# A change to a kernel

A Trainium2 kernel in raw Bass. Each change is traced through the code before it is run; then its result is given, and at the end why.

## The inputs

From the reference program:

~~~python
D_MODEL = 1024
BATCH = 1
SEQ = 256
DEPTH = 2
GRID_W = 64
CTX_LEN = 256
RMS_EPS = 1e-6
ROPE_BASE = 10000.0
FNET_GROUPS = 4
FNET_GROUP_DIM = 64
FNET_WIDTH = FNET_GROUPS * FNET_GROUP_DIM
NA_HEADS = 12
NA_HEAD_DIM = 64
NA_WIDTH = NA_HEADS * NA_HEAD_DIM
NA_KH = 8
NA_KW = 16
NA_KEYW = 2 * NA_KW
NA_NCB = GRID_W // NA_KW
AB_IN = FNET_WIDTH + 3 * NA_WIDTH
AB_OUT = FNET_WIDTH + NA_WIDTH
RET_HEADS = 4
RET_DK = D_MODEL // RET_HEADS
RET_DV = 2 * RET_DK
RET_QK = RET_HEADS * RET_DK
RET_V = RET_HEADS * RET_DV
RET_IN = 2 * RET_QK + 2 * RET_V
RET_CHUNK = 128
N_EXPERTS = 16
N_GROUPS = 4
EXPERTS_PER_GROUP = N_EXPERTS // N_GROUPS
TOP_K = 2
D_EXPERT = D_MODEL // 2
DEPTH_2 = 1
EPS = 1e-6
ATTN_GROUPS = ((128, 1), (512, 4), (2048, 16))
N_GROUPS_2 = 3
HEADS_PER_GROUP = 8
HEAD_DIM = 64
ATTN_WIDTH = HEADS_PER_GROUP * HEAD_DIM
N_ATTN_HEADS = N_GROUPS_2 * HEADS_PER_GROUP
ATTN_QKV_COLS = N_GROUPS_2 * 3 * ATTN_WIDTH
NUM_BUCKETS = 32
REL_MAX_DISTANCE = 1024
def setup_inputs(seed=0):
    out = dict(first_inputs(seed))
    for name, value in second_inputs(seed + 1).items():
        if name != "x":
            out[name + "_2"] = value
    return out
def setup_inputs(seed=0):
    import zlib
    import numpy as np
    out = dict(_drawn_inputs(seed))
    spreads = {}
    factors = {'na_rpb': 8.0,
     'norm_w_2': 3.946,
     'q_norm_w_2': 8.0,
     'k_norm_w_2': 8.0,
     'rel_bias_2': 3.478,
     'lb_fwd_2': 3.077,
     'lb_bwd_2': 3.207,
     'hg_norm_w_2': 8.0}
    for name, (base, spread) in spreads.items():
        noise = np.random.default_rng([zlib.crc32(name.encode()), seed]).standard_normal(out[name].shape)
        drawn = base * np.exp(spread * noise) if base else spread * noise
        out[name] = jnp.asarray(drawn.astype(out[name].dtype))
    for name, factor in factors.items():
        out[name] = (out[name] * factor).astype(out[name].dtype)
    return out
~~~

## The kernel

This version passes the check below. Parts that the changes do not touch are left out, as marked.

~~~python
from contextlib import ExitStack
import numpy as np
import concourse.bass as bass
from concourse import mybir
F32 = mybir.dt.float32
ALU = mybir.AluOpType
ACT = mybir.ActivationFunctionType
AX = mybir.AxisListType
P = 128
D = 1024
KT = D // P
SEQ = 256
T = 2 * SEQ
CTX, LAT = slice(0, SEQ), slice(SEQ, T)
SLOTS = 3
BLK = 4096
BIG = 1e30
EPS = 1e-6
GRID_W = 64
ROWS = SEQ // GRID_W
NA_H = 12
NA_KH, NA_KW = 8, 16
RPB_W = 2 * NA_KW - 1
RPB_HEAD = (2 * NA_KH - 1) * RPB_W
HD = 64
RET_H = 4
EXPERTS = 16
AT_H = 8
AT_G = 3
GROUPS = ((128, 1), (512, 4), (2048, 16))
BUCKETS = 32
HG = 8
CH = 32
NCH = SEQ // CH
B_ADA = 0
B_MIX = B_ADA + 24
B_MIXO = B_MIX + 5
B_MOE0 = B_MIXO + 2
B_RET = B_MOE0 + 48
B_RETO = B_RET + 12
B_MOE1 = B_RETO + 4
B_Z1 = B_MOE1 + 48
B_IB = B_Z1 + 12
B_Z2 = B_IB + 2
B_V2 = B_Z2 + 7
B_PA = B_V2 + 3
B_PB = B_PA + 1
B_WO = B_PB + 2
N_BLK = B_WO + 2
def columns(*parts):
    at, out = 0, {}
    for name, n in parts:
        out[name] = slice(at, at + n)
        at += n
    return out, at
CST, CST_N = columns(("ident", P), ("ones", P), ("ones64", P), ("flip", P), ("flip64", P), ("tie", 16))
CA, CA_N = columns(("dft64", 2 * P), ("cos", 2 * SEQ), ("msin", 2 * SEQ), ("keep8", GRID_W), ("shut8", GRID_W))
CB, CB_N = columns(("rcos", SEQ), ("rsin", SEQ), ("ctx_f", 2 * SEQ), ("ctx_b", 2 * SEQ), ("lat_f", 2 * SEQ),
                   ("lat_b", 2 * SEQ), ("twice", 2 * SEQ))
CC, CC_N = columns(("runs", SEQ), ("mask_f", P), ("mask_b", P), ("onehot", 511), ("shut8", 511))
SM, SM_N = columns(("c2", 2 * KT), ("ada_b", 96), ("norm_g", 4 * KT), ("final_g", KT), ("norm_w2", KT),
# ... lines 62 to 69 left out
def constants():
    f = np.float32
    i128 = np.arange(P)
    cst = np.zeros((P, CST_N), f)
# ... lines 74 to 76 left out
    cst[:, CST["ones64"]] = same64
    cst[:, CST["flip"]] = np.eye(P)[::-1]
    cst[:, CST["flip64"]] = same64 * (i128[:, None] % HD + i128[None] % HD == HD - 1)
    cst[:, CST["tie"]] = (np.arange(4)[None, :] < np.arange(4)[:, None]).reshape(1, 16)
    ca = np.zeros((P, CA_N), f)
    w64 = 2 * np.pi * np.outer(np.arange(64), np.arange(64)) / 64
    same = (i128[:, None] // 64 == i128[None] // 64)
    ca[:, CA["dft64"]] = np.concatenate([np.tile(np.cos(w64), (2, 2)) * same, np.tile(np.sin(w64), (2, 2)) * same], 1)
# ... lines 85 to 116 left out
    sel = np.zeros((EXPERTS, EXPERTS, P), f)
    sel[np.arange(EXPERTS), np.arange(EXPERTS)] = 1
    return dict(cst=cst, ca=ca, cb=cb, cc=cc, sel=sel.reshape(EXPERTS, EXPERTS * P))
def build(nc, w_all, h0, smalls, rpb, cst_d, ca_d, cb_d, cc_d, sel_d, toep_d, out_d, dbg=None):
    ctx = ExitStack()
    with ctx:
        def sb(name, cols):
            return ctx.enter_context(nc.sbuf_tensor(name, [P, cols], F32))
        def sem(name):
            return ctx.enter_context(nc.semaphore(name))
        ps = ctx.enter_context(nc.psum_tensor("ps", [P, 8, 512], F32))
        ring = sb("ring", SLOTS * BLK)
        hT = sb("hT", KT * T)[:, :].rearrange("p (k t) -> p k t", k=KT)
        XT = sb("XT", KT * T)[:, :].rearrange("p (k t) -> p k t", k=KT)
        cst = sb("cst", CST_N)
        sm = sb("sm", SM_N)
        c2s = sb("c2s", 2 * KT)
        modc = sb("modc", 2 * 96)[:, :].rearrange("p (l m s) -> p l m s", l=2, s=2)
# ... lines 135 to 138 left out
        tick = ctx.enter_context(nc.sbuf_tensor("tick", [P, 32], mybir.dt.bfloat16))
        arena = sb("arena", 30400)
        def area(at, cols):
            assert at + cols <= 30400
            return arena[:, at:at + cols]
        ident = cst[:, CST["ident"]]
        ones = cst[:, CST["ones"]]
        ones64 = cst[:, CST["ones64"]]
        flip, flip64 = cst[:, CST["flip"]], cst[:, CST["flip64"]]
# ... lines 148 to 158 left out
        silu_b = area(12288, 1024).rearrange("p (b t) -> p b t", b=2)
        gated = area(13312, 1024).rearrange("p (b t) -> p b t", b=2)
        hid = area(14336, 2048).rearrange("p (m t) -> p m t", m=4)
        sel = area(16384, 2048).rearrange("p (e m) -> p e m", e=EXPERTS)
        rt = area(18432, 1024)
        gateT = area(19456, 512)
        qR = area(0, 2048).rearrange("p (h ab t) -> p h ab t", h=4, ab=2)
        kR = area(2048, 4096).rearrange("p (h ab t) -> p h ab t", h=4, ab=2)
        vR = area(6144, 8192).rearrange("p (t c) -> p t c", t=4)
        gR = area(14336, 4096).rearrange("p (m t) -> p m t", m=16)
# ... lines 169 to 197 left out
        probsT2 = area(0, 768).rearrange("p (k q) -> p k q", k=6)
        ir2 = area(768, 1024).rearrange("p (b t) -> p b t", b=2)
        stat2 = area(1792, 64)
        ld_cst, ld_sm, ld_h, ld_rpb, ld_ca, ld_cb, ld_cc, ld_sel = map(sem, (
            "ld_cst", "ld_sm", "ld_h", "ld_rpb", "ld_ca", "ld_cb", "ld_cc", "ld_sel"))
        ld_bias2 = [sem(f"ld_bias2{j}") for j in range(2)]
        w_full = [sem(f"w_full{j}") for j in range(SLOTS)]
# ... lines 205 to 207 left out
        res_done = sem("res_done")
        dve_step, act_step = sem("dve_step"), sem("act_step")
# ... lines 210 to 215 left out
        rt_mm, rt_sig, gate_ready, gT_mm, gT_ev, gb_mm, gb_ev = map(sem, (
            "rt_mm", "rt_sig", "gate_ready", "gT_mm", "gT_ev", "gb_mm", "gb_ev"))
        up1, up3, silu_rdy, gated_rdy, hid_rdy, dn_mm, dn_free = map(sem, (
            "up1", "up3", "silu_rdy", "gated_rdy", "hid_rdy", "dn_mm", "dn_free"))
        rp_mm, rp_ev, rope_done, lg_ready, dk_arg, dk_exp, dk_rdy, rs_mm, rs_rdy, ro_mm, ro_ev, rn_mm, rn_std, rn_rdy = \
            map(sem, ("rp_mm", "rp_ev", "rope_done", "lg_ready", "dk_arg", "dk_exp", "dk_rdy", "rs_mm", "rs_rdy",
                      "ro_mm", "ro_ev", "rn_mm", "rn_std", "rn_rdy"))
        y_mm, y_ev = sem("y_mm"), sem("y_ev")
# ... lines 224 to 234 left out
        def slot(n, pattern=None, **kw):
            s = ring[:, (n % SLOTS) * BLK:(n % SLOTS + 1) * BLK]
            return s.rearrange(pattern, **kw) if pattern else s
        NORM_COLS = [(0, T), (0, T), (0, T), (SEQ, T), (SEQ, T), (SEQ, T)]
        NA_UNITS = [(seg, h, q) for seg in (1, 0) for h in range(NA_H) for q in range(2)]
        AT_UNITS = [(h, q) for h in range(AT_H) for q in range(2)]
        def na_q(seg, q):
            return slice(seg * SEQ + q * P, seg * SEQ + (q + 1) * P)
        def half(h):
            return slice(HD * (h % 2), HD * (h % 2) + HD)
        block = ctx.enter_context(nc.Block())
        @block.sync
        def _(sp):
            sp.dma_start(sm[:, :], smalls).then_inc(ld_sm, 16)
            for j in range(SLOTS):
                sp.dma_start(slot(j), w_all[j]).then_inc(w_full[j], 16)
                if j == 0:
                    sp.dma_start(cst[:, :], cst_d).then_inc(ld_cst, 16)
                    sp.dma_start(hT, h0).then_inc(ld_h, 16)
            with sp.Fori(0, (N_BLK - SLOTS) // SLOTS) as i:
                for j in range(SLOTS):
                    sp.wait_ge(w_free, i * SLOTS + j + 1)
                    sp.dma_start(slot(j), w_all[i * SLOTS + SLOTS + j]).then_inc(w_full[j], 16)
            for n in range(N_BLK - (N_BLK - SLOTS) % SLOTS, N_BLK):
                sp.wait_ge(w_free, n - SLOTS + 1)
                sp.dma_start(slot(n), w_all[n]).then_inc(w_full[n % SLOTS], 16)
            sp.wait_ge(yo_ev, KT)
            sp.dma_start(out_d, XT[:, :, LAT]).then_inc(out_done, 16)
            sp.wait_ge(out_done, 16)
        @block.gpsimd
        def _(pool):
            pool.dma_start(ca, ca_d).then_inc(ld_ca, 16)
            for layer in range(2):
                pool.wait_ge(res_done, 2 * layer + 1)
                pool.dma_start(sel[0:EXPERTS], sel_d).then_inc(ld_sel, 16)
                pool.wait_ge(res_done, 2 * layer + 2)
                if layer == 0:
                    pool.dma_start(cb, cb_d).then_inc(ld_cb, 16)
            pool.dma_start(cc, cc_d).then_inc(ld_cc, 16)
            pool.wait_ge(tz_rdy, 1)
            pool.dma_start(toep_d, toep[0:24, :]).then_inc(tz_st, 16)
            pool.wait_ge(tz_st, 16)
            pool.wait_ge(hg_done, HG)
            for h in range(AT_H):
                if h >= 2:
                    pool.wait_ge(at_s, 2 * (h - 1))
                for q in range(2):
                    pool.dma_start(bias2[:, h % 2, q], bass.AP(
                        tensor=toep_d.tensor, offset=h * 512 + P - P * q,
                        ap=[[1, P], [AT_H * 512, AT_G], [1, SEQ]])).then_inc(ld_bias2[h % 2], 16)
        @block.tensor
        def _(pe):
            def arrive(n):
                pe.wait_ge(w_full[n % SLOTS], 16 * (n // SLOTS + 1))
            def chain(out, pairs):
                for i, (a, b) in enumerate(pairs):
                    last = nc.tensor.matmul(out, a, b, start=(i == 0), stop=(i == len(pairs) - 1))
                return last
            def release():
                nc.tensor.matmul(ps[0:32, 7, 0:2], tick[:, 0:32], tick[:, 0:2], start=True, stop=True).then_inc(w_free, 1)
            def norm(i):
                a, b = NORM_COLS[i]
                for k in range(KT):
                    pe.wait_ge(nm_sq, KT * i + k + 1)
                    last = nc.tensor.matmul(ps[:, 7, 0:b - a], ones, XT[:, k, a:b], start=(k == 0), stop=(k == KT - 1))
                last.then_inc(nm_ms, 1)
            def router(layer):
                tts = range(4) if layer == 0 else range(2)
                t0 = 0 if layer == 0 else SEQ
                w = sm[:, SM["router_w"]].rearrange("p (k e) -> p k e", k=KT)
                for tt in tts:
                    last = chain(ps[:, 0, tt * 16:tt * 16 + 16],
                                 [(XT[:, k, t0 + tt * P:t0 + (tt + 1) * P], w[:, k]) for k in range(KT)])
                last.then_inc(rt_mm, 1)
                pe.wait_ge(gate_ready, layer + 1)
                for tt in tts:
                    last = nc.tensor.matmul(ps[0:16, 1, tt * P:(tt + 1) * P], rt[:, tt * 16:tt * 16 + 16], ident,
                                            start=True, stop=True)
                last.then_inc(gT_mm, 1)
                pe.wait_ge(gT_ev, layer + 1)
                pe.wait_ge(ld_sel, 16 * (layer + 1))
                n = len(tts) * P
                for e in range(EXPERTS):
                    if e >= 4:
                        pe.wait_ge(gb_ev, EXPERTS * layer + e - 3)
                    nc.tensor.matmul(ps[:, 2 + e % 4, 0:n], sel[0:EXPERTS, e], gateT[0:EXPERTS, 0:n],
                                     start=True, stop=True).then_inc(gb_mm, 1)
                pe.wait_ge(gb_ev, EXPERTS * (layer + 1))
            def experts(layer):
                base = B_MOE0 if layer == 0 else B_MOE1
                t0, n = (0, T) if layer == 0 else (SEQ, SEQ)
                pe.sem_inc(hid_rdy, 2)
# ... lines 327 to 331 left out
                def arrive_e(e, n):
                    pe.wait_ge(w_full[n % SLOTS], e * 16 + 16 * (n // SLOTS + 1))
# ... lines 334 to 441 left out
            norm(1)
            pe.wait_ge(nm_x, 2 * KT)
            router(0)
            experts(0)
            norm(2)
            pe.wait_ge(nm_x, 3 * KT)
            unit = 0
# ... lines 449 to 494 left out
            norm(3)
            pe.wait_ge(nm_x, 4 * KT)
            router(1)
            experts(1)
            norm(4)
            norm(5)
            pe.wait_ge(nm_tmp, 6 * KT)
# ... lines 502 to 642 left out
        def _(act):
            def norm_in(i):
                a, b = NORM_COLS[i]
                if i == 0:
                    act.wait_ge(ld_h, 16)
                elif i < 5:
                    act.wait_ge(res_done, i)
                else:
                    act.wait_ge(nm_tmp, 5 * KT)
                for k in range(KT):
                    nc.scalar.activation(XT[:, k, a:b], hT[:, k, a:b], ACT.Square).then_inc(nm_sq, 1)
                act.wait_ge(nm_ms, i + 1)
                nc.scalar.activation(inv_rms[:, 0:b - a], ps[:, 7, 0:b - a], ACT.Sqrt, bias=eps_col, scale=1.0 / D).then_inc(nm_std, 1)
            def norm_out(i):
                a, b = NORM_COLS[i]
                act.wait_ge(mod_ready, i // 2 + 1)
                for k in range(KT):
                    act.wait_ge(nm_tmp, KT * i + k + 1)
                    for seg in range(a // SEQ, 2):
                        part = XT[:, k, seg * SEQ:(seg + 1) * SEQ]
                        last = nc.scalar.activation(part, part, ACT.Identity, scale=gains[:, i, k, seg:seg + 1],
                                                    bias=modc[:, i // 2, 24 * (i % 2) + k, seg:seg + 1])
                    last.then_inc(nm_x, 1)
            def router(layer):
                nt = 4 if layer == 0 else 2
                act.wait_ge(rt_mm, layer + 1)
                nc.scalar.activation(rt[:, 64:64 + 16 * nt], ps[:, 0, 0:16 * nt], ACT.Sigmoid).then_inc(rt_sig, 1)
                act.wait_ge(gT_mm, layer + 1)
                nc.scalar.activation(gateT[0:EXPERTS, 0:nt * P], ps[0:EXPERTS, 1, 0:nt * P], ACT.Copy).then_inc(gT_ev, 1)
                for e in range(EXPERTS):
                    act.wait_ge(gb_mm, EXPERTS * layer + e + 1)
                    nc.scalar.activation(Gt[:, e, 0:nt * P], ps[:, 2 + e % 4, 0:nt * P], ACT.Copy).then_inc(gb_ev, 1)
            def experts(layer):
                n = T if layer == 0 else SEQ
                with act.Fori(0, EXPERTS) as e:
                    for m in range(4):
                        act.wait_ge(up1, e * 4 + (4 * EXPERTS * layer + m + 1))
                        nc.scalar.activation(silu_b[:, m % 2, 0:n], ps[:, 2 * (m % 2), 0:n], ACT.Silu).then_inc(silu_rdy, 1)
            for r in range(ROWS):
# ... lines 682 to 707 left out
            for i in range(len(NA_UNITS) + 2):
# ... lines 709 to 723 left out
                if i >= 2:
# ... lines 725 to 727 left out
                    nc.scalar.activation(XT[half(h), 2 + h // 2, na_q(seg, q)], ps[half(h), 5 + u % 2, 0:P],
                                         ACT.Copy).then_inc(na_ev, 1)
            norm_in(1)
            norm_out(1)
            router(0)
            experts(0)
            norm_in(2)
            norm_out(2)
            nc.scalar.activation(dec_t[:, 0:8], sm[:, SM["decay"]], ACT.Exp).then_inc(lg_ready, 1)
# ... lines 737 to 771 left out
            norm_in(3)
            norm_out(3)
            router(1)
            experts(1)
            norm_in(4)
            norm_in(5)
            act.wait_ge(lb_s, 1)
# ... lines 779 to 839 left out
        def _(dve):
            steps = [0]
            def link(ins):
                steps[0] += 1
                ins.then_inc(dve_step, 1)
                dve.wait_ge(dve_step, steps[0])
            def norm(i):
                a, b = NORM_COLS[i]
                r = inv_rms[:, 0:b - a]
                dve.wait_ge(nm_std, i + 1)
                link(nc.vector.reciprocal(r, r))
                for k in range(KT):
                    if i < 4:
                        nc.vector.tensor_tensor(XT[:, k, a:b], hT[:, k, a:b], r, ALU.mult).then_inc(nm_tmp, 1)
                    else:
                        g = sm[:, SM["final_g" if i == 4 else "norm_w2"]][:, k:k + 1]
                        nc.vector.scalar_tensor_tensor((hT if i == 4 else XT)[:, k, a:b], hT[:, k, a:b], g, r,
                                                       ALU.mult, ALU.mult).then_inc(nm_tmp, 1)
            def rank(src, out, q):
                bj = src.unsqueeze(2).broadcast_to([P, q, 4, 4])
                bi = src.unsqueeze(3).broadcast_to([P, q, 4, 4])
                gt = rt[:, 192:192 + 16 * q].rearrange("p (q i j) -> p q i j", q=q, i=4)
                eq = rt[:, 448:448 + 16 * q].rearrange("p (q i j) -> p q i j", q=q, i=4)
                tie = cst[:, CST["tie"]].unsqueeze(1).broadcast_to([P, q, 16])
                nc.vector.tensor_tensor(gt, bj, bi, ALU.is_gt)
                link(nc.vector.tensor_tensor(eq, bj, bi, ALU.is_equal))
                eqf = rt[:, 448:448 + 16 * q].rearrange("p (q x) -> p q x", q=q)
                link(nc.vector.tensor_tensor(eqf, eqf, tie, ALU.mult))
                link(nc.vector.tensor_tensor(eqf, eqf, rt[:, 192:192 + 16 * q].rearrange("p (q x) -> p q x", q=q), ALU.add))
                link(nc.vector.tensor_reduce(out, eq, AX.X, ALU.add))
            def router(layer):
                nt = 4 if layer == 0 else 2
                q = 4 * nt
                scores = rt[:, 64:64 + 16 * nt]
                biased = rt[:, 128:128 + 16 * nt]
                rk = rt[:, 704:704 + 4 * q]
                gs, grk, den = rt[:, 768:768 + q], rt[:, 800:800 + q], rt[:, 832:832 + nt]
                val = rt[:, 896:896 + 4 * q]
                v3 = lambda x: x.rearrange("p (q j) -> p q j", j=4)
                dve.wait_ge(rt_sig, layer + 1)
                link(nc.vector.tensor_tensor(biased.rearrange("p (t e) -> p t e", t=nt), scores.rearrange("p (t e) -> p t e", t=nt),
                                             sm[:, SM["router_b"]].unsqueeze(1).broadcast_to([P, nt, 16]), ALU.add))
                rank(v3(biased), v3(rk), q)
                link(nc.vector.tensor_scalar(rk, rk, 1.5, None, ALU.is_lt))
                link(nc.vector.tensor_tensor(val, rk, biased, ALU.mult))
                link(nc.vector.tensor_reduce(gs, v3(val), AX.X, ALU.add))
                rank(v3(gs), v3(grk), nt)
                link(nc.vector.tensor_scalar(grk, grk, 0.5, None, ALU.is_lt))
                link(nc.vector.tensor_tensor(v3(rk), v3(rk), grk.unsqueeze(2).broadcast_to([P, q, 4]), ALU.mult))
                link(nc.vector.tensor_tensor(val, rk, scores, ALU.mult))
                link(nc.vector.tensor_reduce(den, val.rearrange("p (t e) -> p t e", t=nt), AX.X, ALU.add))
                link(nc.vector.reciprocal(den, den))
                nc.vector.tensor_tensor(rt[:, 0:16 * nt].rearrange("p (t e) -> p t e", t=nt), val.rearrange("p (t e) -> p t e", t=nt),
                                        den.unsqueeze(2).broadcast_to([P, nt, 16]), ALU.mult).then_inc(gate_ready, 1)
            def experts(layer):
                t0, n = (0, T) if layer == 0 else (SEQ, SEQ)
                u0, d0 = 4 * EXPERTS * layer, 8 * EXPERTS * layer
                dc = (8 * EXPERTS + 2) * layer + 2
                for k in range(KT):
                    last = nc.vector.memset(acc[:, k, 0:n], 0.0)
                link(last)
                dve.wait_ge(gb_ev, EXPERTS * (layer + 1))
                with dve.Fori(0, EXPERTS) as e:
                    for m in range(4):
                        dve.wait_ge(up3, e * 4 + (u0 + m + 1))
                        nc.vector.tensor_tensor(gated[:, m % 2, 0:n], ps[:, 2 * (m % 2) + 1, 0:n],
                                                Gt[:, bass.ds(e, 1), 0:n].rearrange("p e t -> p (e t)"), ALU.mult).then_inc(gated_rdy, 1)
                        dve.wait_ge(gated_rdy, e * 4 + (u0 + m + 1))
                        dve.wait_ge(silu_rdy, e * 4 + (u0 + m + 1))
                        nc.vector.tensor_tensor(hid[:, m, 0:n], gated[:, m % 2, 0:n], silu_b[:, m % 2, 0:n],
                                                ALU.mult).then_inc(hid_rdy, 1)
                    for m in range(8):
                        dve.wait_ge(dn_mm, e * 8 + (d0 + m + 1))
                        nc.vector.tensor_tensor(acc[:, m, 0:n], acc[:, m, 0:n], ps[:, 4 + m % 2, 0:n], ALU.add).then_inc(dn_free, 1)
                dve.wait_ge(dn_free, dc + 8 * EXPERTS)
                for m in range(KT):
                    for seg in range(t0 // SEQ, 2):
                        part = hT[:, m, seg * SEQ:(seg + 1) * SEQ]
                        last = nc.vector.scalar_tensor_tensor(part, acc[:, m, seg * SEQ - t0:(seg + 1) * SEQ - t0],
                                                              modc[:, layer, 40 + m, seg:seg + 1], part, ALU.mult, ALU.add)
                last.then_inc(res_done, 1)
# ... lines 921 to 939 left out
                        gains[:, n], modc[:, layer, 24 * j + 8:24 * j + 16], 1.0,
                        sm[:, SM["norm_g"]][:, KT * n:KT * (n + 1)].unsqueeze(2).broadcast_to([P, KT, 2]), ALU.add, ALU.mult)
                last.then_inc(mod_ready, 1)
            dve.wait_ge(ld_h, 16)
            norm(0)
            for i in range(len(NA_UNITS) + 1):
                if i < len(NA_UNITS):
# ... lines 947 to 959 left out
            for m in range(8):
                dve.wait_ge(mo_mm, m + 1)
                for seg in range(2):
                    part = hT[:, m, seg * SEQ:(seg + 1) * SEQ]
                    last = nc.vector.scalar_tensor_tensor(part, ps[:, m % 4, seg * SEQ:(seg + 1) * SEQ],
                                                          modc[:, 0, 16 + m, seg:seg + 1], part, ALU.mult, ALU.add)
                last.then_inc(mo_ev if m < 7 else res_done, 1)
            norm(1)
            router(0)
            experts(0)
            norm(2)
            dve.wait_ge(lg_ready, 1)
            nc.vector.tensor_scalar(dec_t[:, 8:16], dec_t[:, 0:8], -1.0, 1.0, ALU.mult, ALU.add).then_inc(lg_ready, 1)
            dve.wait_ge(lg_ready, 3)
            link(nc.vector.tensor_scalar(dec_t[:, 24:32], dec_t[:, 8:16], -1.0, 1.0, ALU.mult, ALU.add))
# ... lines 975 to 1017 left out
            for m in range(8):
                dve.wait_ge(y_mm, m + 1)
                nc.vector.scalar_tensor_tensor(hT[:, m, LAT], ps[:, m % 4, 0:SEQ], modc[:, 1, 16 + m, 1:2], hT[:, m, LAT],
                                               ALU.mult, ALU.add).then_inc(y_ev if m < 7 else res_done, 1)
            norm(3)
            router(1)
            experts(1)
            norm(4)
            dve.wait_ge(nm_tmp, 5 * KT)
            norm(5)
# ... lines 1028 to 1066 left out
            def gla_keys(h):
                for d in range(2):
                    if h:
                        dve.wait_ge(K_used, 2 * (h - 1) + d + 1)
                    K = zf[:, d]
# ... lines 1072 to 1086 left out
            for h in range(HG):
# ... lines 1088 to 1092 left out
                F, B = ps[:, 2 * (h % 2)], ps[:, 2 * (h % 2) + 1]
# ... lines 1094 to 1145 left out
def columns_of(v):
    return np.ascontiguousarray(v.reshape(-1, P).T)
# ... lines 1148 to 1151 left out
def kernel(**inputs):
# ... lines 1153 to 1156 left out
    for layer in range(2):
# ... lines 1158 to 1161 left out
        w1 = a["moe_w1"][layer].reshape(EXPERTS, KT, P, 512).transpose(0, 2, 1, 3).reshape(EXPERTS, P, BLK)
        w3 = a["moe_w3"][layer].reshape(EXPERTS, KT, P, 512).transpose(0, 2, 1, 3).reshape(EXPERTS, P, BLK)
        w2 = a["moe_w2"][layer].reshape(EXPERTS, 4, P, D).transpose(0, 2, 1, 3).reshape(EXPERTS, P, BLK)
# ... lines 1165 to 1172 left out
    w2 = weight_blocks(a["w_in_2"][0], D, 512)
# ... lines 1174 to 1178 left out
    w_all = np.concatenate(blocks)
    h0 = np.concatenate([a["ctx"][0], a["x"][0]]).T.reshape(KT, P, T).transpose(1, 0, 2)
# ... lines 1181 to 1185 left out
    smalls = np.concatenate([
# ... lines 1187 to 1189 left out
        rows(a["ret_decay"]), np.tile(a["q_norm_w_2"][0].T, (2, 1)), np.tile(a["k_norm_w_2"][0].T, (2, 1)), lb,
# ... lines 1191 to 1195 left out
    nc = bacc.Bacc("TRN2", target_bir_lowering=False, num_devices=1)
    args = {k: nc.dram_tensor(k, v.shape, F32, kind="ExternalInput").ap() for k, v in arrays.items()}
    args["toep_d"] = nc.dram_tensor("toep_d", (24, 512), F32, kind="Internal").ap()
    args["out_d"] = nc.dram_tensor("out_d", (P, KT, SEQ), F32, kind="ExternalOutput").ap()
    build(nc, **args)
    r = run(nc, [arrays], core_ids=[0])
    return r.results[0]["out_d"].transpose(1, 0, 2).reshape(D, SEQ).T[None]
~~~

## The check

Each version is built for the chip and then run in the instruction-level simulator with its race detector on. The run must end, and the outputs must be finite and agree with the reference within bounds. A version can fail by a data race, a semaphore race, a deadlock, NaN or inf, wrong values, a read of memory that it has not written, or a refusal by the build. The simulator fills memory that was never written with NaN and refuses most reads of bytes that still belong to an earlier tile. The race detector takes semaphore waits and drains, with what follows from them, as order. Queue order serves between TensorE's matmuls and transposes, except in the row-tile case below; on another engine it does not order a compute instruction's write after an earlier compute instruction's read, whatever the distance. It also counts as data races, when nothing orders them, two engines on one PSUM bank and 32-partition quadrant, reads included; two matmuls from different row tiles of one tiling mode into one bank and quadrant; and two Pool instructions in which different Q7 cores both read or both write the same 16 partitions, the cores being counted from each operand's start partition. A wait on an engine's compute instruction covers its earlier compute instructions. Most reads of SBUF or PSUM bytes last written under another tensor's name are refused, padding included.

## Change 1, to the kernel above

~~~diff
--- before.py
+++ after.py
@@ -3,6 +3,9 @@
 import concourse.bass as bass
 from concourse import mybir
 F32 = mybir.dt.float32
+BF16 = mybir.dt.bfloat16
+I32 = mybir.dt.int32
+U32 = mybir.dt.uint32
 ALU = mybir.AluOpType
 ACT = mybir.ActivationFunctionType
 AX = mybir.AxisListType
@@ -53,7 +56,7 @@
         out[name] = slice(at, at + n)
         at += n
     return out, at
-CST, CST_N = columns(("ident", P), ("ones", P), ("ones64", P), ("flip", P), ("flip64", P), ("tie", 16))
+CST, CST_N = columns(("ident", P), ("ones", P), ("ones64", P), ("flip", P), ("flip64", P), ("tri", P), ("iota", P), ("tie", 16), ("tok", 8), ("row1", 16))
 CA, CA_N = columns(("dft64", 2 * P), ("cos", 2 * SEQ), ("msin", 2 * SEQ), ("keep8", GRID_W), ("shut8", GRID_W))
 CB, CB_N = columns(("rcos", SEQ), ("rsin", SEQ), ("ctx_f", 2 * SEQ), ("ctx_b", 2 * SEQ), ("lat_f", 2 * SEQ),
                    ("lat_b", 2 * SEQ), ("twice", 2 * SEQ))
@@ -77,6 +80,10 @@
     cst[:, CST["ones64"]] = same64
     cst[:, CST["flip"]] = np.eye(P)[::-1]
     cst[:, CST["flip64"]] = same64 * (i128[:, None] % HD + i128[None] % HD == HD - 1)
+    cst[:, CST["tri"]] = i128[:, None] < i128[None]
+    cst[:, CST["iota"]] = i128[None]
+    cst[:, CST["tok"]] = np.stack([np.tile(i128[:, None], (1, 4)), np.tile(np.arange(4)[None], (P, 1))], -1).reshape(P, 8)
+    cst[:, CST["row1"]] = P * np.arange(EXPERTS)[None] + 1
     cst[:, CST["tie"]] = (np.arange(4)[None, :] < np.arange(4)[:, None]).reshape(1, 16)
     ca = np.zeros((P, CA_N), f)
     w64 = 2 * np.pi * np.outer(np.arange(64), np.arange(64)) / 64
@@ -117,7 +124,7 @@
     sel = np.zeros((EXPERTS, EXPERTS, P), f)
     sel[np.arange(EXPERTS), np.arange(EXPERTS)] = 1
     return dict(cst=cst, ca=ca, cb=cb, cc=cc, sel=sel.reshape(EXPERTS, EXPERTS * P))
-def build(nc, w_all, h0, smalls, rpb, cst_d, ca_d, cb_d, cc_d, sel_d, toep_d, out_d, dbg=None):
+def build(nc, w_all, h0, smalls, rpb, cst_d, ca_d, cb_d, cc_d, sel_d, toep_d, xtok_d, y_d, out_d):
     ctx = ExitStack()
     with ctx:
         def sb(name, cols):
@@ -159,9 +166,19 @@
         silu_b = area(12288, 1024).rearrange("p (b t) -> p b t", b=2)
         gated = area(13312, 1024).rearrange("p (b t) -> p b t", b=2)
         hid = area(14336, 2048).rearrange("p (m t) -> p m t", m=4)
-        sel = area(16384, 2048).rearrange("p (e m) -> p e m", e=EXPERTS)
+        sel = area(21504, 2048).rearrange("p (e m) -> p e m", e=EXPERTS)
         rt = area(18432, 1024)
         gateT = area(19456, 512)
+        xtok = area(0, 4096).rearrange("p (t c) -> p t c", t=4)
+        slots = area(4096, 4096).bitcast(BF16).rearrange("p (t e s) -> p t e s", t=4, e=EXPERTS)
+        xg = area(8192, 2048).rearrange("p (b c) -> p b c", b=2)
+        xeT = area(10240, 2048).rearrange("p (b k s) -> p b k s", b=2, k=KT)
+        es = area(12288, 1024).rearrange("p (b f) -> p b f", b=2)
+        eh = area(13312, 1024).rearrange("p (b f) -> p b f", b=2)
+        ehT = area(14336, 1024).rearrange("p (b k s) -> p b k s", b=2, k=4)
+        ey = area(15360, 2048).rearrange("p (b c) -> p b c", b=2)
+        cg = area(0, 8192).rearrange("p (w t c) -> p w t c", w=2, t=4)
+        rt2 = area(19968, 512)
         qR = area(0, 2048).rearrange("p (h ab t) -> p h ab t", h=4, ab=2)
         kR = area(2048, 4096).rearrange("p (h ab t) -> p h ab t", h=4, ab=2)
         vR = area(6144, 8192).rearrange("p (t c) -> p t c", t=4)
@@ -198,6 +215,10 @@
         probsT2 = area(0, 768).rearrange("p (k q) -> p k q", k=6)
         ir2 = area(768, 1024).rearrange("p (b t) -> p b t", b=2)
         stat2 = area(1792, 64)
+        slot_tok = ctx.enter_context(nc.sbuf_tensor("slot_tok", [P, EXPERTS], I32))
+        tok_row = ctx.enter_context(nc.sbuf_tensor("tok_row", [P, 8], I32))
+        fullest = ctx.enter_context(nc.sbuf_tensor("fullest", [P, 1], I32))
+        tok_bf = ctx.enter_context(nc.sbuf_tensor("tok_bf", [P, 8], BF16))
         ld_cst, ld_sm, ld_h, ld_rpb, ld_ca, ld_cb, ld_cc, ld_sel = map(sem, (
             "ld_cst", "ld_sm", "ld_h", "ld_rpb", "ld_ca", "ld_cb", "ld_cc", "ld_sel"))
         ld_bias2 = [sem(f"ld_bias2{j}") for j in range(2)]
@@ -217,6 +238,13 @@
             "rt_mm", "rt_sig", "gate_ready", "gT_mm", "gT_ev", "gb_mm", "gb_ev"))
         up1, up3, silu_rdy, gated_rdy, hid_rdy, dn_mm, dn_free = map(sem, (
             "up1", "up3", "silu_rdy", "gated_rdy", "hid_rdy", "dn_mm", "dn_free"))
+        xt_mm, xt_ev, x_st, sel_rdy, pos_mm, full_rdy, slots_rdy, ix_mm, ix_rdy = map(sem, (
+            "xt_mm", "xt_ev", "x_st", "sel_rdy", "pos_mm", "full_rdy", "slots_rdy", "ix_mm", "ix_rdy"))
+        f_x, f_xa, f_xd, f_u1, f_u3, f_s, f_h, f_ht, f_he, f_d, f_ya, f_yd, f_cmb, f_cT = map(sem, (
+            "f_x", "f_xa", "f_xd", "f_u1", "f_u3", "f_s", "f_h", "f_ht", "f_he", "f_d", "f_ya", "f_yd", "f_cmb", "f_cT"))
+        f_c = sem("f_c")
+        xg_ld, y_st = ([[sem(f"{n}{i}{j}") for j in range(2)] for i in range(2)] for n in ("xg_ld", "y_st"))
+        c_ld = [sem(f"c_ld{i}") for i in range(2)]
         rp_mm, rp_ev, rope_done, lg_ready, dk_arg, dk_exp, dk_rdy, rs_mm, rs_rdy, ro_mm, ro_ev, rn_mm, rn_std, rn_rdy = \
             map(sem, ("rp_mm", "rp_ev", "rope_done", "lg_ready", "dk_arg", "dk_exp", "dk_rdy", "rs_mm", "rs_rdy",
                       "ro_mm", "ro_ev", "rn_mm", "rn_std", "rn_rdy"))
@@ -242,6 +270,13 @@
             return slice(seg * SEQ + q * P, seg * SEQ + (q + 1) * P)
         def half(h):
             return slice(HD * (h % 2), HD * (h % 2) + HD)
+        def by_load(eng, layer, routed, dense):
+            eng.wait_ge(full_rdy, layer + 1)
+            load = eng.value_load(fullest[0:1, 0:1], min_val=0, max_val=T)
+            with eng.If(load < P + 1):
+                routed(layer)
+            with eng.Else():
+                dense(layer)
         block = ctx.enter_context(nc.Block())
         @block.sync
         def _(sp):
@@ -263,10 +298,28 @@
             sp.wait_ge(out_done, 16)
         @block.gpsimd
         def _(pool):
+            def gather(layer):
+                nt = 4 if layer == 0 else 2
+                pool.wait_ge(ix_rdy, layer + 1)
+                pool.wait_ge(x_st, 64 if layer == 0 else 96)
+                for e in range(EXPERTS):
+                    if e >= 2:
+                        pool.wait_ge(f_x, EXPERTS * layer + e - 1)
+                    pool.indirect_dma_start(xg[:, e % 2], None, xtok_d, bass.IndirectOffsetOnAxis(
+                        ap=slot_tok[:, e:e + 1].bitcast(U32), axis=0)).then_inc(xg_ld[layer][e % 2], 16)
+                for j in range(2):
+                    pool.wait_ge(y_st[layer][j], 128)
+                for t in range(nt):
+                    for w in range(2):
+                        pool.indirect_dma_start(cg[:, w, t], None, y_d, bass.IndirectOffsetOnAxis(
+                            ap=tok_row[:, 4 * w + t:4 * w + t + 1].bitcast(U32), axis=0)).then_inc(c_ld[layer], 16)
+            def ungather(layer):
+                pool.nop()
             pool.dma_start(ca, ca_d).then_inc(ld_ca, 16)
             for layer in range(2):
                 pool.wait_ge(res_done, 2 * layer + 1)
                 pool.dma_start(sel[0:EXPERTS], sel_d).then_inc(ld_sel, 16)
+                by_load(pool, layer, gather, ungather)
                 pool.wait_ge(res_done, 2 * layer + 2)
                 if layer == 0:
                     pool.dma_start(cb, cb_d).then_inc(ld_cb, 16)
@@ -306,7 +359,23 @@
                     last = chain(ps[:, 0, tt * 16:tt * 16 + 16],
                                  [(XT[:, k, t0 + tt * P:t0 + (tt + 1) * P], w[:, k]) for k in range(KT)])
                 last.then_inc(rt_mm, 1)
+                for tt in tts:
+                    if tt >= 2:
+                        pe.wait_ge(xt_ev, 4 * layer + tt - 1)
+                    for k in range(KT):
+                        last = nc.tensor.transpose(ps[:, 1 + 2 * (tt % 2) + k // 4, (k % 4) * P:(k % 4 + 1) * P],
+                                                   XT[:, k, t0 + tt * P:t0 + (tt + 1) * P], ident)
+                    last.then_inc(xt_mm, 1)
+                pe.wait_ge(sel_rdy, layer + 1)
+                chosen = lambda tt: rt[:, 704 + tt * 16:720 + tt * 16]
+                for tt in tts:
+                    chain(ps[:, 5, tt * 16:tt * 16 + 16],
+                          [(ones, chosen(j)) for j in range(tt)] + [(cst[:, CST["tri"]], chosen(tt))])
+                chain(ps[:, 5, 64:80], [(ones, chosen(j)) for j in tts]).then_inc(pos_mm, 1)
+            def spread_gates(layer):
+                tts = range(4) if layer == 0 else range(2)
                 pe.wait_ge(gate_ready, layer + 1)
+                pe.wait_ge(xt_ev, 4 * layer + len(tts))
                 for tt in tts:
                     last = nc.tensor.matmul(ps[0:16, 1, tt * P:(tt + 1) * P], rt[:, tt * 16:tt * 16 + 16], ident,
                                             start=True, stop=True)
@@ -320,6 +389,76 @@
                     nc.tensor.matmul(ps[:, 2 + e % 4, 0:n], sel[0:EXPERTS, e], gateT[0:EXPERTS, 0:n],
                                      start=True, stop=True).then_inc(gb_mm, 1)
                 pe.wait_ge(gb_ev, EXPERTS * (layer + 1))
+            def routed(layer):
+                for s_, n in ((up1, 64), (up3, 64), (hid_rdy, 2), (dn_free, 2), (dn_mm, 128), (gT_mm, 1), (gb_mm, 16)):
+                    pe.sem_inc(s_, n)
+                nt = 4 if layer == 0 else 2
+                c = EXPERTS * layer
+                base = B_MOE0 if layer == 0 else B_MOE1
+                pe.wait_ge(slots_rdy, layer + 1)
+                for e in range(EXPERTS):
+                    last = chain(ps[:, 6, 2 * e:2 * e + 2],
+                                 [(slots[:, t, e], tok_bf[:, 2 * t:2 * t + 2]) for t in range(nt)])
+                last.then_inc(ix_mm, 1)
+                w1, w3 = (slot(base + j, "p (k m) -> p k m", k=KT) for j in range(2))
+                w2 = slot(base + 2, "p (k m) -> p k m", k=4)
+                def arrive_e(e, n):
+                    pe.wait_ge(w_full[n % SLOTS], e * 16 + 16 * (n // SLOTS + 1))
+                def turn_rows(e, j, half_e, first):
+                    pe.wait_ge(xg_ld[layer][j], half_e * 16 + 16)
+                    if not first:
+                        pe.wait_ge(f_xa, e + c)
+                        pe.wait_ge(f_xd, e + c)
+                    for k in range(KT):
+                        last = nc.tensor.transpose(ps[:, k // 4, (k % 4) * P:(k % 4 + 1) * P],
+                                                   xg[:, j, k * P:(k + 1) * P], ident)
+                    last.then_inc(f_x, 1)
+                def turn(e, j, first, last_e, half_e):
+                    some = not (first and j == 0)
+                    pe.wait_ge(f_xa, e + (c + 1))
+                    pe.wait_ge(f_xd, e + (c + 1))
+                    for n, w, bank, free, done in ((0, w1, 2, f_s, f_u1), (1, w3, 3, f_h, f_u3)):
+                        arrive_e(e, base + n)
+                        if some:
+                            pe.wait_ge(free, e + c)
+                        chain(ps[:, bank, :], [(xeT[:, j, k], w[:, k]) for k in range(KT)]).then_inc(done, 1)
+                        release()
+                    if not last_e:
+                        turn_rows(e + 1, 1 - j, half_e + j, False)
+                    pe.wait_ge(f_h, e + (c + 1))
+                    if some:
+                        pe.wait_ge(f_he, e + c)
+                    for k in range(4):
+                        last = nc.tensor.transpose(ps[:, 4, k * P:(k + 1) * P], eh[:, j, k * P:(k + 1) * P], ident)
+                    last.then_inc(f_ht, 1)
+                    arrive_e(e, base + 2)
+                    pe.wait_ge(f_he, e + (c + 1))
+                    for n, free in ((0, f_ya), (1, f_yd)):
+                        if some:
+                            pe.wait_ge(free, e + c)
+                        chain(ps[:, 5 + n, :], [(ehT[:, j, k], w2[:, k, n * 512:(n + 1) * 512]) for k in range(4)]).then_inc(f_d, 1)
+                    release()
+                turn_rows(0, 0, 0, layer == 0)
+                for j in range(2):
+                    turn(j, j, True, False, 0)
+                with pe.Fori(1, EXPERTS // 2 - 1) as i:
+                    for j in range(2):
+                        turn(i * 2 + j, j, False, False, i)
+                for j in range(2):
+                    turn(EXPERTS - 2 + j, j, False, j == 1, EXPERTS // 2 - 1)
+                for m in range(KT):
+                    if m >= 2:
+                        pe.wait_ge(f_cT, KT * layer + m - 1)
+                    for t in range(nt):
+                        if m == 0:
+                            pe.wait_ge(f_cmb, 4 * layer + t + 1)
+                        last = nc.tensor.transpose(ps[:, m % 2, t * P:(t + 1) * P], cg[:, 0, t, m * P:(m + 1) * P], ident)
+                    last.then_inc(f_c, 1)
+            def dense(layer):
+                for s_, n in ((f_x, 16), (f_u1, 16), (f_u3, 16), (f_ht, 16), (f_d, 32), (ix_mm, 1), (f_c, 8)):
+                    pe.sem_inc(s_, n)
+                spread_gates(layer)
+                experts(layer)
             def experts(layer):
                 base = B_MOE0 if layer == 0 else B_MOE1
                 t0, n = (0, T) if layer == 0 else (SEQ, SEQ)
@@ -442,7 +581,7 @@
             norm(1)
             pe.wait_ge(nm_x, 2 * KT)
             router(0)
-            experts(0)
+            by_load(pe, 0, routed, dense)
             norm(2)
             pe.wait_ge(nm_x, 3 * KT)
             unit = 0
@@ -495,7 +634,7 @@
             norm(3)
             pe.wait_ge(nm_x, 4 * KT)
             router(1)
-            experts(1)
+            by_load(pe, 1, routed, dense)
             norm(4)
             norm(5)
             pe.wait_ge(nm_tmp, 6 * KT)
@@ -667,11 +806,49 @@
                 nt = 4 if layer == 0 else 2
                 act.wait_ge(rt_mm, layer + 1)
                 nc.scalar.activation(rt[:, 64:64 + 16 * nt], ps[:, 0, 0:16 * nt], ACT.Sigmoid).then_inc(rt_sig, 1)
+                for tt in range(nt):
+                    act.wait_ge(xt_mm, 4 * layer + tt + 1)
+                    nc.scalar.activation(xtok[:, tt], ps[:, 1 + 2 * (tt % 2):3 + 2 * (tt % 2), :].rearrange("p b c -> p (b c)"),
+                                         ACT.Copy).then_inc(xt_ev, 1)
+                    act.wait_ge(xt_ev, 4 * layer + tt + 1)
+                    act.dma_start(xtok_d[tt * P:(tt + 1) * P], xtok[:, tt]).then_inc(x_st, 16)
+            def routed(layer):
+                for s_, n in ((silu_rdy, 64), (gT_ev, 1), (gb_ev, 16)):
+                    act.sem_inc(s_, n)
+                c = EXPERTS * layer
+                def copy_rows(e, j):
+                    act.wait_ge(f_x, e + (c + 1))
+                    nc.scalar.activation(xeT[:, j, 0:4], ps[:, 0, :].rearrange("p (k s) -> p k s", k=4), ACT.Copy).then_inc(f_xa, 1)
+                def turn(e, j, first, last_e, half_e):
+                    act.wait_ge(f_u1, e + (c + 1))
+                    nc.scalar.activation(es[:, j], ps[:, 2, :], ACT.Silu).then_inc(f_s, 1)
+                    if not last_e:
+                        copy_rows(e + 1, 1 - j)
+                    act.wait_ge(f_d, e * 2 + (2 * c + 1))
+                    if not first:
+                        act.wait_ge(y_st[layer][j], half_e * 16)
+                    nc.scalar.activation(ey[:, j, 0:512], ps[:, 5, :], ACT.Copy).then_inc(f_ya, 1)
+                    act.wait_ge(f_ya, e + (c + 1))
+                    act.wait_ge(f_yd, e + (c + 1))
+                    act.dma_start(y_d[bass.ds(e * P, P)], ey[:, j]).then_inc(y_st[layer][j], 16)
+                copy_rows(0, 0)
+                for j in range(2):
+                    turn(j, j, True, False, 0)
+                with act.Fori(1, EXPERTS // 2 - 1) as i:
+                    for j in range(2):
+                        turn(i * 2 + j, j, False, False, i)
+                for j in range(2):
+                    turn(EXPERTS - 2 + j, j, False, j == 1, EXPERTS // 2 - 1)
+            def dense(layer):
+                for s_, n in ((f_xa, 16), (f_s, 16), (f_ya, 16)):
+                    act.sem_inc(s_, n)
+                nt = 4 if layer == 0 else 2
                 act.wait_ge(gT_mm, layer + 1)
                 nc.scalar.activation(gateT[0:EXPERTS, 0:nt * P], ps[0:EXPERTS, 1, 0:nt * P], ACT.Copy).then_inc(gT_ev, 1)
                 for e in range(EXPERTS):
                     act.wait_ge(gb_mm, EXPERTS * layer + e + 1)
                     nc.scalar.activation(Gt[:, e, 0:nt * P], ps[:, 2 + e % 4, 0:nt * P], ACT.Copy).then_inc(gb_ev, 1)
+                experts(layer)
             def experts(layer):
                 n = T if layer == 0 else SEQ
                 with act.Fori(0, EXPERTS) as e:
@@ -730,7 +907,7 @@
             norm_in(1)
             norm_out(1)
             router(0)
-            experts(0)
+            by_load(act, 0, routed, dense)
             norm_in(2)
             norm_out(2)
             nc.scalar.activation(dec_t[:, 0:8], sm[:, SM["decay"]], ACT.Exp).then_inc(lg_ready, 1)
@@ -772,7 +949,7 @@
             norm_in(3)
             norm_out(3)
             router(1)
-            experts(1)
+            by_load(act, 1, routed, dense)
             norm_in(4)
             norm_in(5)
             act.wait_ge(lb_s, 1)
@@ -885,16 +1062,104 @@
                 link(nc.vector.tensor_reduce(gs, v3(val), AX.X, ALU.add))
                 rank(v3(gs), v3(grk), nt)
                 link(nc.vector.tensor_scalar(grk, grk, 0.5, None, ALU.is_lt))
-                link(nc.vector.tensor_tensor(v3(rk), v3(rk), grk.unsqueeze(2).broadcast_to([P, q, 4]), ALU.mult))
+                nc.vector.tensor_tensor(v3(rk), v3(rk), grk.unsqueeze(2).broadcast_to([P, q, 4]), ALU.mult).then_inc(sel_rdy, 1)
+                dve.wait_ge(sel_rdy, layer + 1)
                 link(nc.vector.tensor_tensor(val, rk, scores, ALU.mult))
                 link(nc.vector.tensor_reduce(den, val.rearrange("p (t e) -> p t e", t=nt), AX.X, ALU.add))
                 link(nc.vector.reciprocal(den, den))
                 nc.vector.tensor_tensor(rt[:, 0:16 * nt].rearrange("p (t e) -> p t e", t=nt), val.rearrange("p (t e) -> p t e", t=nt),
                                         den.unsqueeze(2).broadcast_to([P, nt, 16]), ALU.mult).then_inc(gate_ready, 1)
+                dve.wait_ge(pos_mm, layer + 1)
+                link(nc.vector.tensor_reduce(rt2[:, 448:449], ps[:, 5, 64:80], AX.X, ALU.max))
+                nc.vector.tensor_copy(fullest[:, :], rt2[:, 448:449]).then_inc(full_rdy, 1)
+            def routed(layer):
+                steps.append(steps[0])
+                for s_, n in ((gated_rdy, 64), (hid_rdy, 64), (dn_free, 128)):
+                    dve.sem_inc(s_, n)
+                nt = 4 if layer == 0 else 2
+                c = EXPERTS * layer
+                te = lambda x: x.rearrange("p (t e) -> p t e", t=nt)
+                n16 = 16 * nt
+                chosen, gates = rt[:, 704:704 + n16], rt[:, 0:n16]
+                at, val, top = rt2[:, 0:n16], rt2[:, 64:64 + n16], rt2[:, 128:128 + n16]
+                tmp, tmp2 = rt2[:, 192:192 + n16], rt2[:, 256:256 + n16]
+                rmax, rsum, gmax, gmin = (rt2[:, 320 + 8 * j:320 + 8 * j + nt] for j in range(4))
+                link(nc.vector.scalar_tensor_tensor(at, ps[:, 5, 0:n16], 1.0, chosen, ALU.add, ALU.mult))
+                link(nc.vector.tensor_scalar(at, at, -1.0, None, ALU.add))
+                iota = cst[:, CST["iota"]].unsqueeze(1).broadcast_to([P, EXPERTS, P])
+                for t in range(nt):
+                    last = nc.vector.tensor_tensor(slots[:, t], iota, at[:, 16 * t:16 * t + 16].unsqueeze(2).broadcast_to([P, EXPERTS, P]),
+                                                   ALU.is_equal)
+                last.then_inc(slots_rdy, 1)
+                link(nc.vector.tensor_tensor(te(tmp), te(ps[:, 5, 0:n16]), cst[:, CST["row1"]].unsqueeze(1).broadcast_to([P, nt, 16]), ALU.add))
+                link(nc.vector.tensor_tensor(val, tmp, chosen, ALU.mult))
+                nc.vector.tensor_reduce(rsum, te(val), AX.X, ALU.add)
+                link(nc.vector.tensor_reduce(rmax, te(val), AX.X, ALU.max))
+                nc.vector.tensor_scalar(tok_row[:, 0:nt], rmax, -1.0, None, ALU.add)
+                link(nc.vector.tensor_tensor(te(top), te(val), rmax.unsqueeze(2).broadcast_to([P, nt, 16]), ALU.is_equal))
+                link(nc.vector.tensor_tensor(rsum, rsum, rmax, ALU.subtract))
+                nc.vector.tensor_scalar(tok_row[:, 4:4 + nt], rsum, -1.0, None, ALU.add)
+                link(nc.vector.tensor_tensor(tmp, top, gates, ALU.mult))
+                link(nc.vector.tensor_tensor(tmp2, gates, tmp, ALU.subtract))
+                nc.vector.tensor_reduce(gmax, te(tmp), AX.X, ALU.add)
+                link(nc.vector.tensor_reduce(gmin, te(tmp2), AX.X, ALU.add))
+                dve.wait_ge(ix_mm, layer + 1)
+                pair = ps[:, 6, 0:32].rearrange("p (e h) -> p e h", h=2)
+                link(nc.vector.tensor_copy(rt2[:, 384:416].rearrange("p (e h) -> p e h", h=2), pair))
+                pair = rt2[:, 384:416].rearrange("p (e h) -> p e h", h=2)
+                nc.vector.scalar_tensor_tensor(slot_tok[:, :], pair[:, :, 1], float(P), pair[:, :, 0], ALU.mult,
+                                               ALU.add).then_inc(ix_rdy, 1)
+                def copy_rows(e, j):
+                    dve.wait_ge(f_x, e + (c + 1))
+                    nc.vector.tensor_copy(xeT[:, j, 4:8], ps[:, 1, :].rearrange("p (k s) -> p k s", k=4)).then_inc(f_xd, 1)
+                def turn(e, j, first, last_e, half_e):
+                    dve.wait_ge(f_u3, e + (c + 1))
+                    dve.wait_ge(f_s, e + (c + 1))
+                    nc.vector.tensor_tensor(eh[:, j], es[:, j], ps[:, 3, :], ALU.mult).then_inc(f_h, 1)
+                    if not last_e:
+                        copy_rows(e + 1, 1 - j)
+                    dve.wait_ge(f_ht, e + (c + 1))
+                    nc.vector.tensor_copy(ehT[:, j], ps[:, 4, :].rearrange("p (k s) -> p k s", k=4)).then_inc(f_he, 1)
+                    dve.wait_ge(f_d, e * 2 + (2 * c + 2))
+                    if not first:
+                        dve.wait_ge(y_st[layer][j], half_e * 16)
+                    nc.vector.tensor_copy(ey[:, j, 512:1024], ps[:, 6, :]).then_inc(f_yd, 1)
+                copy_rows(0, 0)
+                for j in range(2):
+                    turn(j, j, True, False, 0)
+                with dve.Fori(1, EXPERTS // 2 - 1) as i:
+                    for j in range(2):
+                        turn(i * 2 + j, j, False, False, i)
+                for j in range(2):
+                    turn(EXPERTS - 2 + j, j, False, j == 1, EXPERTS // 2 - 1)
+                dve.wait_ge(c_ld[layer], 32 * nt)
+                for t in range(nt):
+                    link(nc.vector.tensor_scalar(cg[:, 0, t], cg[:, 0, t], gmax[:, t:t + 1], None, ALU.mult))
+                    nc.vector.scalar_tensor_tensor(cg[:, 0, t], cg[:, 1, t], gmin[:, t:t + 1], cg[:, 0, t], ALU.mult,
+                                                   ALU.add).then_inc(f_cmb, 1)
+                t0 = 0 if layer == 0 else SEQ
+                for m in range(KT):
+                    dve.wait_ge(f_c, KT * layer + m + 1)
+                    for seg in range(t0 // SEQ, 2):
+                        part = hT[:, m, seg * SEQ:(seg + 1) * SEQ]
+                        last = nc.vector.scalar_tensor_tensor(part, ps[:, m % 2, seg * SEQ - t0:(seg + 1) * SEQ - t0],
+                                                              modc[:, layer, 40 + m, seg:seg + 1], part, ALU.mult, ALU.add)
+                    last.then_inc(f_cT if m < KT - 1 else res_done, 1)
+                dve.sem_inc(f_cT, 1)
+                steps.append(steps[0])
+            def dense(layer):
+                for s_, n in ((f_xd, 16), (f_h, 16), (f_he, 16), (f_yd, 16), (f_cT, 8), (f_cmb, 4 if layer == 0 else 2),
+                              (ix_rdy, 1), (slots_rdy, 1)):
+                    dve.sem_inc(s_, n)
+                after, steps[0] = steps.pop(), steps.pop()
+                experts(layer)
+                dve.sem_inc(dve_step, after - steps[0])
+                steps[0] = after
             def experts(layer):
                 t0, n = (0, T) if layer == 0 else (SEQ, SEQ)
                 u0, d0 = 4 * EXPERTS * layer, 8 * EXPERTS * layer
                 dc = (8 * EXPERTS + 2) * layer + 2
+                dve.wait_ge(x_st, 64 if layer == 0 else 96)
                 for k in range(KT):
                     last = nc.vector.memset(acc[:, k, 0:n], 0.0)
                 link(last)
@@ -940,6 +1205,8 @@
                         gains[:, n], modc[:, layer, 24 * j + 8:24 * j + 16], 1.0,
                         sm[:, SM["norm_g"]][:, KT * n:KT * (n + 1)].unsqueeze(2).broadcast_to([P, KT, 2]), ALU.add, ALU.mult)
                 last.then_inc(mod_ready, 1)
+            dve.wait_ge(ld_cst, 16)
+            nc.vector.tensor_copy(tok_bf[:, :], cst[:, CST["tok"]])
             dve.wait_ge(ld_h, 16)
             norm(0)
             for i in range(len(NA_UNITS) + 1):
@@ -966,7 +1233,7 @@
                 last.then_inc(mo_ev if m < 7 else res_done, 1)
             norm(1)
             router(0)
-            experts(0)
+            by_load(dve, 0, routed, dense)
             norm(2)
             dve.wait_ge(lg_ready, 1)
             nc.vector.tensor_scalar(dec_t[:, 8:16], dec_t[:, 0:8], -1.0, 1.0, ALU.mult, ALU.add).then_inc(lg_ready, 1)
@@ -1021,7 +1288,7 @@
                                                ALU.mult, ALU.add).then_inc(y_ev if m < 7 else res_done, 1)
             norm(3)
             router(1)
-            experts(1)
+            by_load(dve, 1, routed, dense)
             norm(4)
             dve.wait_ge(nm_tmp, 5 * KT)
             norm(5)
@@ -1196,6 +1463,8 @@
     nc = bacc.Bacc("TRN2", target_bir_lowering=False, num_devices=1)
     args = {k: nc.dram_tensor(k, v.shape, F32, kind="ExternalInput").ap() for k, v in arrays.items()}
     args["toep_d"] = nc.dram_tensor("toep_d", (24, 512), F32, kind="Internal").ap()
+    args["xtok_d"] = nc.dram_tensor("xtok_d", (T, D), F32, kind="Internal").ap()
+    args["y_d"] = nc.dram_tensor("y_d", (EXPERTS * P, D), F32, kind="Internal").ap()
     args["out_d"] = nc.dram_tensor("out_d", (P, KT, SEQ), F32, kind="ExternalOutput").ap()
     build(nc, **args)
     r = run(nc, [arrays], core_ids=[0])
~~~

### Trace

1. Hunks in order.
- Header: dtype names BF16, I32, U32.
- `CST` gains `tri`, `iota`, `tok`, `row1`: 280 more fp32 columns, filled in `constants`.
- `build` takes `xtok_d`, `y_d`.
- Areas: `sel` moves from 16384 to 21504..23552. New: `xtok` 0..4096, `slots` 4096..8192 as bf16, `xg` 8192, `xeT` 10240, `es` 12288, `eh` 13312, `ehT` 14336, `ey` 15360..17408, `cg` 0..8192, `rt2` 19968..20480.
- New tensors `slot_tok`, `tok_row`, `fullest`, `tok_bf`, and 34 semaphores.
- `by_load`: value load, If/Else on every compute queue.
- Pool: `gather` with indirect DMAs; `ungather`.
- PE router: transposes to banks 1-4, positions to bank 5; `spread_gates` split out; `routed`, `dense`.
- ACT: `xtok` copies and stores, `routed`, `dense`.
- DVE: `sel_rdy`, `full_rdy`, `routed`, `dense`, an `x_st` wait in `experts`, the `tok_bf` copy.
- Host: two internal DRAM tensors.

2. Router banks. PE fills banks 1-2 for tt=0, 3-4 for tt=1, and for tt=2 waits `xt_ev` 4·layer+1. ACT reads exactly those pairs. Layer 0 totals `xt_ev` 4; layer 1 starts with at least 4 although it adds only 2, and its waits are 4+tt+1 = 5, 6. Bank 5 goes to DVE after `pos_mm`. No overlap.

3. Position arithmetic. `tri` is i<j as lhsT, so the output counts earlier chosen tokens, plus `ones` for earlier tiles. `at = (pos+1)*chosen-1` gives -1 for unchosen, which matches no iota value. Columns 64:80 hold the totals; DVE takes their max into `fullest`. Values are exact small integers.

4. Index matmul. `slots[:, t, e]` and `tok_bf[:, 2t:2t+2]` are both bf16; p ≤ 127 and t ≤ 3 are exact. `pair[...,1]*128 + pair[...,0]` gives the token; empty slots give token 0. Who orders `tok_bf`? DVE writes it long before `slots_rdy`, which PE awaits.

5. Combine rows. `val = (pos+128e+1)*chosen`; its max minus 1, and sum minus max minus 1, are the two rows. `gmax` follows the same top expert. Each in-place or reused operand lies behind a `link`. For layer 1, `tok_row` columns 0:2 and 4:6 match `4*w+t`.

6. Gather loop. e=0,1 are free; e=2 needs `f_x` ≥ 1, so the transposes of expert 0 are done; e=15 needs 14. PE: expert 0 waits `xg_ld[.][0]` 16, expert 1 `xg_ld[.][1]` 16, expert 2 through `half_e + j = 1` waits 32, expert 14 (from i=6, j=1) waits 128. Values agree, one DMA in flight per semaphore.

7. First use of banks 0-4 in `routed(0)`. `turn_rows(0,...)` skips the `f_xa` wait. Does ACT still read banks 1-4? The gather waited `x_st` 64, whose stores follow `act.wait_ge(xt_ev, ...)`, so `xg_ld` carries that order. The sigmoid on bank 0 is behind `rt_sig` and `slots_rdy`.

8. Steady turn. Bank 2 waits `f_s`, 3 `f_h`, 4 `f_he`, 5 `f_ya`, 6 `f_yd`, each at e+c. At e=0 banks 5 and 6 are behind `f_he` 1+c, after DVE's reads of positions and `pair`. `es[j]`: ACT at e waits `f_u1`, and PE had waited `f_h` for e-1. `eh`, `ehT` and `xeT` are rewritten after later PE increments. Each reuse has its chain.

9. Stores. `ey[j]` is rewritten after `y_st` half_e·16 on both ACT and DVE; the store waits `f_ya` and `f_yd`. Eight stores per parity give 128, as Pool waits. `c_ld` gets 2·nt·16 = 32·nt. Every row of `y_d` is written before `cg` gathers. Three `release()` calls per expert keep `w_free` in step.

10. Ending. PE m=2 waits `f_cT` 1, m=7 waits 6. Could `dve.sem_inc(f_cT, 1)` satisfy a wait early? DVE reaches it after `f_c` 8, issued after PE's last such wait, so no.

11. Step counter. `steps` becomes [s', s, s']; dense pops s' and s, links once, and adds s'-(s+1). Compensating totals (64, 64, 128; 16s; `f_d` 32; `f_c` 8) match the other branch.

12. Space. Ring, hT, XT and arena take 203520 bytes of about 212992; `cst` now takes about 3.7 KB. Part of the widths of `sm` and the small buffers lies in left-out lines, so the sum cannot be formed.

13. Moved read: who now waits on `ld_sel`? The old router did `pe.wait_ge(ld_sel, 16 * (layer + 1))` always. That line now sits in `spread_gates`, called only from `dense`. Pool still runs `pool.dma_start(sel[0:EXPERTS], sel_d).then_inc(ld_sel, 16)` before `by_load` in both layers. Which branch? 1024 choices over 16 experts average 64 in layer 0, and 32 in layer 1; a load of 128 or less looks likely but is not certain.

14. Follow the routed path. Layer 0: the sel DMA writes partitions 0-15 of 21504..23552 and reaches 16 with no waiter. Pool then waits `ix_rdy`, `x_st`, `f_x`, `y_st`, none of them that DMA's completion. Layer 1: Pool waits `res_done` 3 and writes the same bytes again. `res_done` descends from gathers and compute, not from `ld_sel`. The Trainium skill's DMA page ("Two DMAs through the same engine are not ordered") says one queue does not order when writes land; only the completion semaphore does. So two writes of `sel` have no order. Retention and later arena buffers that may cover 21504 upward would also be unordered with it; their areas are left out.

15. Could another DMA's wait cover it? `xg_ld` reaching 16 speaks for its own transfer under the same page. If the detector takes Pool's DMA queue as completing in order, the fault would vanish. No printed line supplies a wait.

16. Weighing. Arithmetic, loop counts and banks hold. The one fault found is the lost `ld_sel` wait on the routed path, leaving the first sel load unordered with the second and perhaps with earlier-met overwrites. The forecast is a data race, with doubt over how the detector orders DMAs of one queue.

Verdict before the run: it fails with a data race (chance of passing: 42 in 100).

### Result

The version passed the check.

## Why change 1 passed

A near version failed with a data race:

~~~text
PsumBankConflict: PSUM bank conflict (core 0): PE WRITE(ps) and the earlier Activation READ(ps) both use PSUM bank 1, partitions 0-31, and nothing orders them: the earlier instruction is Activation instruction #247 and engine PE is only synchronized with Activation instructions through #245.
Prior Instruction I-5752 : ACT Activation wait:S[xt_mm]>=3 out=[dt.float32@arena_set+2048:[[30400, 128], [1, 1024]]] in=[dt.float32@ps_set+512:[[4096, 128], [1, 1024]], 0, 1, 0] func=ActivationFunctionType.Copy  update:S[xt_ev]++1
[cut]
~~~

From that version to this one:

~~~diff
--- before.py
+++ after.py
@@ -274,5 +274,5 @@
             eng.wait_ge(full_rdy, layer + 1)
             load = eng.value_load(fullest[0:1, 0:1], min_val=0, max_val=T)
-            with eng.If(load < 1):
+            with eng.If(load < P + 1):
                 routed(layer)
             with eng.Else():
@@ -376,4 +376,5 @@
                 tts = range(4) if layer == 0 else range(2)
                 pe.wait_ge(gate_ready, layer + 1)
+                pe.wait_ge(xt_ev, 4 * layer + len(tts))
                 for tt in tts:
                     last = nc.tensor.matmul(ps[0:16, 1, tt * P:(tt + 1) * P], rt[:, tt * 16:tt * 16 + 16], ident,
~~~

The place that could most easily have broken is the dense branch's first write to PSUM. The new transposes fill banks 1-2 and 3-4, and ACT copies them into `xtok`. `spread_gates` then writes `ps[0:16, 1, ...]`, which is bank 1. Its older wait, `gate_ready`, descends from the sigmoid and DVE and says nothing about these copies.

The line that orders them is `pe.wait_ge(xt_ev, 4 * layer + len(tts))`: 4 in layer 0, and 6 in layer 1.

The near version lacked that line, and its `load < 1` sent every nonzero load to `dense`. Its message pairs a PE write with ACT's read of bank 1 under `xt_mm>=3`, output at arena offset 2048. That is the copy for tt=2. PE's last wait there, for tt=3, was `xt_ev` 2, so it covered the copies only through tt=1.

In the routed branch the order comes another way: `xg_ld` follows `x_st`, and each store follows its `xt_ev` wait.

The deciding rule is that two engines on one PSUM bank and quadrant need an order, reads included. It stands in the check, the message and the Trainium skill's PSUM page. Which branch the passing run took is not shown; the dense branch with the new wait may be not run.

On a chip. No chip run of this version is shown, and a pass in the simulator leaves that open.

The trace in hindsight. Steps 14 and 15 went wrong. They held that "No printed line supplies a wait" for the `sel` load in the routed branch. The semaphore increments were not traced far enough. By the Trainium skill's DMA page, a DMA issued from GpSimd has all 16 engines post their increment, and each increment lands only after every earlier write from its engine. So `xg_ld` at 16, posted by a later gather on the same Pool queue, also speaks for the `sel` load. PE waits for it, and Pool's later waits on `f_x` and `y_st` descend from it. That argument was available before the run. Whether the checker reasons this way is not shown; the pass shows only that it reported nothing.

Step 2 ended with "No overlap" after following banks 1-4 only as far as the router. No step visited the dense branch's bank 1 write or quoted the `xt_ev` wait in `spread_gates`. Step 7 did close the routed branch correctly.

To carry over. When a change puts new PSUM traffic ahead of an existing branch, check in each branch that the first write to each of those banks waits for the last new read. Before calling a Pool-queue load unordered, check whether a later Pool DMA's full count on all 16 engines covers it.
